# A change to a kernel

A Trainium2 kernel in raw Bass. Each change is traced through the code before it is run; then its result is given, and at the end why.

## The inputs

From the reference program:

~~~python
D_MODEL = 1024
BATCH = 1
SEQ = 128
DEPTH = 1
DEC_BATCH = 1
DEC_SEQ = 1024
PAST_LEN = 128
GRID_W = 64
D_FOURIER = 512
N_FOURIER_GROUPS = 8
FOURIER_GROUP = D_FOURIER // N_FOURIER_GROUPS
D_RWKV = D_MODEL - D_FOURIER
HEAD_SIZE = 64
N_RWKV_HEADS = D_RWKV // HEAD_SIZE
DECAY_LORA = 64
ICLR_LORA = 64
GATE_LORA = 128
D_RWKV_IN = 3 * D_RWKV + 2 * DECAY_LORA + 2 * ICLR_LORA + GATE_LORA
D_IN = D_FOURIER + D_RWKV_IN
D_FF = 2816
N_MOD = 9
RMS_EPS = 1e-6
GN_EPS = 64e-5
kernel_name = 'hybrid_fnet_rwkv7_diffusion_step'
_drawn_inputs = setup_inputs
def setup_inputs(seed: int = 0) -> dict:
    key = jax.random.key(seed)
    ks = jax.random.split(key, 32)
    f32 = jnp.float32
    def nrm(k, shape, s):
        return jax.random.normal(k, shape, f32) * s
    def unif(k, shape, lo, hi):
        return jax.random.uniform(k, shape, f32, lo, hi)
    L = DEPTH
    st_shape = (DEC_BATCH, DEPTH, N_RWKV_HEADS, HEAD_SIZE, HEAD_SIZE)
    return {
        'x_prompt': nrm(ks[0], (BATCH, SEQ, D_MODEL), 1.0),
        'x_sample': nrm(ks[1], (DEC_BATCH, DEC_SEQ, D_MODEL), 1.0),
        'state_fwd': nrm(ks[2], st_shape, 0.5),
        'state_bwd': nrm(ks[3], st_shape, 0.5),
        'c': nrm(ks[4], (DEC_BATCH, D_MODEL), 1.0),
        'c_ctx': nrm(ks[5], (D_MODEL,), 1.0),
        'w_mod': nrm(ks[6], (L, D_MODEL, N_MOD * D_MODEL), 0.5 * D_MODEL ** -0.5),
        'b_mod': nrm(ks[7], (L, N_MOD * D_MODEL), 0.02),
        'norm_g': 1.0 + nrm(ks[8], (L, 3, D_MODEL), 0.05),
        'ffn_w_gate': nrm(ks[9], (L, 2, D_MODEL, D_FF), D_MODEL ** -0.5),
        'ffn_w_up': nrm(ks[10], (L, 2, D_MODEL, D_FF), D_MODEL ** -0.5),
        'ffn_w_down': nrm(ks[11], (L, 2, D_FF, D_MODEL), D_FF ** -0.5),
        'w_in': nrm(ks[12], (L, D_MODEL, D_IN), D_MODEL ** -0.5),
        'shift_mu': unif(ks[13], (L, D_RWKV_IN), 0.2, 0.8),
        'decay_w0': unif(ks[14], (L, 2, D_RWKV), -6.0, -1.0),
        'decay_w2': nrm(ks[15], (L, 2, DECAY_LORA, D_RWKV), 0.5 * DECAY_LORA ** -0.5),
        'iclr_a0': nrm(ks[16], (L, 2, D_RWKV), 0.1),
        'iclr_a2': nrm(ks[17], (L, 2, ICLR_LORA, D_RWKV), 0.5 * ICLR_LORA ** -0.5),
        'gate_g2': nrm(ks[18], (L, GATE_LORA, D_RWKV), GATE_LORA ** -0.5),
        'k_k': 0.85 + nrm(ks[19], (L, D_RWKV), 0.05),
        'k_a': 1.0 + nrm(ks[20], (L, D_RWKV), 0.05),
        'r_k': nrm(ks[21], (L, D_RWKV), 0.1),
        'ln_x_w': 1.0 + nrm(ks[22], (L, D_RWKV), 0.05),
        'ln_x_b': nrm(ks[23], (L, D_RWKV), 0.02),
        'w_out': nrm(ks[24], (L, D_MODEL, D_MODEL), D_MODEL ** -0.5),
        'final_norm': 1.0 + nrm(ks[25], (D_MODEL,), 0.05),
    }
def setup_inputs(seed=0):
    import zlib
    import numpy as np
    out = dict(_drawn_inputs(seed))
    spreads = {}
    factors = {'state_fwd': 8.0, 'state_bwd': 8.0, 'ln_x_w': 8.0, 'ln_x_b': 34.479}
    for name, (base, spread) in spreads.items():
        noise = np.random.default_rng([zlib.crc32(name.encode()), seed]).standard_normal(out[name].shape)
        drawn = base * np.exp(spread * noise) if base else spread * noise
        out[name] = jnp.asarray(drawn.astype(out[name].dtype))
    for name, factor in factors.items():
        out[name] = (out[name] * factor).astype(out[name].dtype)
    return out
~~~

## The kernel

This version passes the check below. Parts that the changes do not touch are left out, as marked.

~~~python
from contextlib import ExitStack
from itertools import count
import numpy as np
import concourse.bass as bass
from concourse import mybir
ALU = mybir.AluOpType
ACT = mybir.ActivationFunctionType
F32 = mybir.dt.float32
F32R = mybir.dt.float32r
BF16 = mybir.dt.bfloat16
P = 128
D = 1024
# ... lines 13 to 17 left out
NC = 3
CW = T // NC
# ... lines 20 to 26 left out
HS = 64
NCH = T // HS
SCH = TS // HS
BI = 16
NZ = 15
DECAY = float(np.exp(-0.5))
RMS_EPS = 1e-6
GN_EPS = 64e-5
PRM = {}
for _name, _n in (("c", 8), ("c_ctx", 8), ("norm_g", 24), ("final_norm", 8), ("shift_mu", 15), ("w0", 8), ("a0", 8),
                  ("k_k", 4), ("k_a", 4), ("r_k", 4), ("ln_w", 4), ("ln_b", 4)):
    PRM[_name] = sum(n for _, n in PRM.values()), _n
NPRM = sum(n for _, n in PRM.values())
C_ID, C_MASK, C_ONE, C_BLK, C_CLS, C_OFF = 0, 128, 384, 512, 640, 644
# ... lines 41 to 63 left out
class Steps:
    def __init__(self, sem, names):
        self.sem, self.names, self.n = sem, list(names), 0
        self.count = {name: i + 1 for i, name in enumerate(self.names)}
        assert len(self.count) == len(self.names)
    def did(self, name, ins):
        assert self.names[self.n] == name, (self.names[self.n], name)
        self.n += 1
        ins.then_inc(self.sem, 1)
    def wait(self, eng, name):
        eng.wait_ge(self.sem, self.count[name])
# ... lines 75 to 77 left out
    def sem(self, name):
        s = self.ctx.enter_context(self.nc.semaphore(name))
        self.sems.append(s)
        return s
# ... lines 82 to 98 left out
def keep_clock(pe, sb, out, columns, n=1):
    for _ in range(n):
        pe.matmul(out[:, 0:columns], sb["cst"][:, C_ID:C_ID + P], sb["cst"][:, 0:columns], start=True, stop=True)
# ... lines 102 to 114 left out
        pe_t = Steps(pe_s, ["prm", "bias"] + [f"x{n}" for n in range(2 * NT)])
        dve_t = Steps(dve_s, ["prm", "bias"] + [f"x{n}" for n in range(0, 2 * NT, 2)])
        act_t = Steps(act_s, [f"x{n}" for n in range(1, 2 * NT, 2)])
# ... lines 118 to 163 left out
                dve_t.did("prm", dve.tensor_copy(sb["prm"][:, :], ps[:, 6, 0:NPRM]))
                pe_t.wait(dve, "bias")
                dve_t.did("bias", dve.tensor_copy(sb["bmod"][:, :], ps[:, 7, 0:NMOD * KD]))
# ... lines 167 to 179 left out
        turned, quad_copied, own, done = st.sem("turned"), st.sem("quad_copied"), st.sem("own"), st.sem("done")
# ... lines 181 to 241 left out
                steps = Steps(done, ["bias", "sc", "g", "h0", "h2"])
                steps.did("bias", dve.tensor_tensor(mod[:, :, :], mod[:, :, :],
                                                    sb["bmod"][:, :].unsqueeze(2).to_broadcast([P, NMOD * KD, 2]), ALU.add))
# ... lines 245 to 251 left out
                    last = dve.tensor_tensor(m, m, sb["prm"][:, at + i * KD:at + (i + 1) * KD].unsqueeze(2)
                                             .to_broadcast([P, KD, 2]), ALU.mult)
# ... lines 254 to 258 left out
        self.sb, self.i, self.h_hi, self.h_lo, self.inv, self.ps, self.stats, self.banks = \
            sb, i, h_hi, h_lo, inv, ps, stats, banks
        self.sq, self.nrm, self.acc = tmp
        self.final = h_lo is None
        self.pe_t = Steps(st.sem("norm_pe"), [f"{n}{c}" for c in range(NC) for n in ("sum", "wide")])
        self.act_t = Steps(st.sem("norm_act"), [
            *self.names("sq", 0, 0, KD), *self.names("sq", 1, 0, KD // 2), "sqrt0", *self.names("sq", 1, KD // 2, KD),
            *self.hi(0, 0, 3), "sqrt1", *self.hi(0, 3, KD),
            *[x for k in range(4) for x in (*self.names("sq", 2, 2 * k, 2 * k + 2), *self.hi(1, k, k + 1))],
            *self.hi(1, 4, 6), "sqrt2", *self.hi(1, 6, KD), *self.hi(2, 0, KD)])
        self.dve_t = Steps(st.sem("norm_dve"), [
            *self.names("acc", 0, 1, KD), *self.names("acc", 1, 1, KD // 2), "ms0", *self.names("acc", 1, KD // 2, KD),
            "inv0", "wide0", *self.chunk(0, 0, 2), "ms1", *self.chunk(0, 2, 4), "inv1", *self.chunk(0, 4, 5), "wide1",
            *self.chunk(0, 5, KD + 1),
            *[x for k in range(4) for x in (*self.names("acc", 2, max(1, 2 * k), 2 * k + 2), *self.chunk(1, k, k + 1))],
            *self.chunk(1, 4, 6), "ms2", *self.chunk(1, 6, 7), "inv2", *self.chunk(1, 7, 8), "wide2",
            *self.chunk(1, 8, KD + 1), *self.chunk(2, 0, KD + 1)])
    @staticmethod
    def names(name, c, first, last):
        return [f"{name}{c}_{k}" for k in range(first, last)]
# ... lines 279 to 322 left out
        inv = self.inv[:, c * NC:(c + 1) * NC]
# ... lines 324 to 354 left out
        cols = slice(c * NC, (c + 1) * NC)
# ... lines 356 to 358 left out
        inv = self.inv[:, c * NC:(c + 1) * NC]
# ... lines 360 to 365 left out
    def dve_head(self, dve):
        self.dve_sums(dve, 0, 1, KD)
        self.dve_sums(dve, 1, 1, KD // 2)
        self.dve_mean(dve, 0)
        self.dve_sums(dve, 1, KD // 2, KD)
        self.dve_inverse(dve, 0)
        self.dve_widen(dve, 0)
# ... lines 373 to 380 left out
        rstd, x = self.ps[:, self.banks[c], 0:CW], self.sb["x"]
# ... lines 382 to 410 left out
    G0, U0, G1, U1, D0, D1 = range(UNITS)
# ... lines 412 to 490 left out
                def split(g, u):
                    act.wait_ge(raw_in[u % RAW], (g * 2 + (u // RAW + 1)) * 16)
                    act.activation(w_hi[:, u, :], raw[:, u % RAW, :], ACT.Copy).then_inc(w_hi_s, 1)
# ... lines 494 to 529 left out
                def split(g, u):
                    dve.wait_ge(w_hi_s, g * UNITS + (u + 1))
                    dve.tensor_tensor(w_lo[:, u, :], raw[:, u % RAW, :], w_hi[:, u, :].bitcast(F32), ALU.subtract)\
                       .then_inc(w_lo_s, 1)
# ... lines 534 to 682 left out
                mt = Steps(mu_s, ["m0", "m1", "m2", "m3", "one", "up", "down"])
# ... lines 684 to 744 left out
        pe_t = Steps(st.sem("pe_s"), ["p0", "p1", "h"] + TOK + ["prompt", "mid"] + [f"{n}{j}" for j in range(NP) for n in "SC"])
        dve_t = Steps(st.sem("dve_s"), ["zero", "first", "e", "o"] + [n for n in TOK if n[0] == "e"] + ["mid"] +
                      [f"{n}{j}" for j in range(NP) for n in ("plus", "minus")])
        act_t = Steps(st.sem("act_s"), ["p0", "p1", "h"] + [n for n in TOK if n[0] == "o"] + ["prompt"] +
                      [f"S{j}" for j in range(NP)])
# ... lines 750 to 855 left out
        act_t = Steps(st.sem("act_s"), ["w0", "w1"] + [f"m{k}" for k in range(KD)] + [f"w{o}" for o in range(2, KD)])
        dve_t = Steps(st.sem("dve_s"), ["w0", "w1"] + [f"m{k}" for k in range(KD)] +
                      [n for o in range(KD) for n in [f"x{o}_{c}" for c in range(NC)] + [f"w{o + 2}"] * (o + 2 < KD)])
        pe_t = Steps(st.sem("pe_s"), [f"o{o}_{c}" for o in range(KD) for c in range(NC)])
# ... lines 860 to 939 left out
        self.reset = sbuf("reset", [P, T], BF16)
        self.w2, self.a2, self.g2 = sbuf("w2", [P, P]), sbuf("a2", [P, P]), sbuf("g2", [P, P])
        self.pp = sbuf("pp", [P, 10])
        self.pn = sbuf("pn", [P, 10])
        self.kk = sbuf("kk", [P, T])
        self.sq = sbuf("sq", [P, T])
        self.bonus = sbuf("bonus", [P, T])
        self.inv = sbuf("inv", [P, 2 * NT])
        self.rkv = sbuf("rkv", [P, 3, T])
        self.ar = sbuf("ar", [P, 2, 2, T])
        self.bk = sbuf("bk", [P, 2, NCH, 2, HS])
        self.gr = sbuf("gr", [P, 2, 2, NCH, 2 * HS])
        self.bt = sbuf("bt", [P, 2, NCH, P])
        self.sv = sbuf("sv", [P, 2, 2, NCH, HS])
        wt = sbuf("wt", [P, 2, 2, NCH, HS])
        self.work = sbuf("work", [P, 6144])
        self.pc = sbuf("pc", [P, 2, NCH])
        self.m = sbuf("m", [P, 2, 2, HS])
        self.mp = sbuf("mp", [P, 2, HS])
        self.m0 = sbuf("m0", [P, 2, HS])
        self.st = sbuf("st", [P, 2, HS])
# ... lines 961 to 964 left out
        self.sw, self.ai = [[w[:, n * T:(n + 1) * T] for n in (m, m + 1)] for m in (0, 2)]
        self.e1, self.e2 = [[g[:, n * T:(n + 1) * T] for n in (m, m + 1)] for m in (4, 6)]
def by_chunk(t):
    return t.rearrange("p (c n) -> p c n", c=NCH)
def reverse(t, d):
    return t[:, ::-1] if d else t
def head_sums(pe, sb, ps, x, tiles=range(NT)):
    for t in tiles:
        last = pe.matmul(ps[:, 2 * t:2 * t + 2], x[:, t * P:(t + 1) * P], sb["cst"][:, C_BLK:C_BLK + P:HS],
                         start=True, stop=True)
    return last
def spread(pe, sb, ps, wide, c):
    for t in range(NC):
        last = pe.matmul(ps[:, t * P:(t + 1) * P], wide[:, (c * NC + t) * P:(c * NC + t + 1) * P],
                         sb["cst"][:, C_ID:C_ID + P], start=True, stop=True)
    return last
# ... lines 981 to 992 stand in the diff
        self.io, self.sb, self.rw, self.zd, self.p, self.ps = io, sb, rw, zd, p, ps
# ... lines 994 to 1007 stand in the diff
        return self.rw.pn[:, PP[name]:PP[name] + 1]
    def sync(self, sp):
        rw, cols = self.rw, bass.ds(self.p * P, P)
        for n in (1, 0, 2):
            sp.dma_start(rw.rkv[:, n, :], self.zd[bass.ds(self.p + NP * n, 1), :, :].rearrange("a p t -> p (a t)"))\
              .then_inc(self.z_in[n], 16)
        for dst, name, sem in ((rw.w2, "decay_w2", self.w_in[0]), (rw.a2, "iclr_a2", self.w_in[1])):
            sp.dma_start(dst[:, :], self.io[name][0].rearrange("d i n -> (d i) n")[:, cols]).then_inc(sem, 16)
    def pe(self, pe, i):
        rw = self.rw
# ... lines 1018 to 1039 left out
    def act(self, act, i):
        rw, t = self.rw, self.act_t
        if i == 0:
            act.wait_ge(self.z_in[1], 16)
            self.dve_t.wait(act, "ka1")
            t.did("kraw", act.activation(rw.kk[:, :], rw.rkv[:, 1, :], ACT.Identity, scale=self.par("k_k")))
            t.wait(act, "kraw")
            t.did("sq", act.activation(rw.sq[:, :], rw.kk[:, :], ACT.Square))
        for name in self.act_names(i):
            if name == "sqrt":
# ... lines 1050 to 1109 stand in the diff
        lora_in, lora_s, ones = st.sem("lora_in"), st.sem("lora_s"), st.sem("ones")
        zeros, zeros_out = st.sem("zeros"), st.sem("zeros_out")
        prep = Prep(st, io, sb, rw, zd, 0, ps)
        with st.block() as block:
# ... lines 1114 to 1139 left out
            def _(dve):
                dve.memset(rw.reset[:, :], 1.0).then_inc(ones, 1)
# ... lines 1142 to 1149 stand in the diff
    inv = rw.mp[:, 0, 0:2 * NT]
    par = lambda n: rw.pp[:, PP[n]:PP[n] + 1]
    with Stage(nc) as st, nc.psum_tensor(fresh("p_ps"), [P, 8, 512], F32) as ps:
        lo, hi = ps[:, 0:3, 0:CW], ps[:, 3:6, 0:CW]
        pe_t = Steps(st.sem("pe_s"), ["mean", "gate", "var", "rstd"])
        dve_t = Steps(st.sem("dve_s"), ["y", "centre", "var", "inv", "wide", "norm", "bonus", "gate"])
        act_t = Steps(st.sem("act_s"), ["sq", "sqrt", "affine"])
# ... lines 1157 to 1200 left out
                dve_t.did("bonus", dve.tensor_tensor(y, y, rw.bonus[:, :], ALU.add))
                pe_t.wait(dve, "gate")
                dve_t.wait(dve, "bonus")
                dve_t.did("gate", dve.tensor_tensor(b3(y), hi, b3(y), ALU.mult))
# ... lines 1205 to 1208 left out
def rw_pair(nc, io, sb, rw, zd, md, nd, ud, utd, p, done, more):
    GC, NU = 3, 6
    NG, NB, LANES = NCH // GC, NCH // NU, 2 * 2 * NCH
    G1 = 2 * NG
    rows_of = [slice(HS * h, HS * h + HS) for h in range(2)]
    work, ident = rw.work, sb["cst"][:, C_ID:C_ID + P]
    rkv = rw.rkv[:, :, :].rearrange("p n t -> p (n t)")
# ... lines 1216 to 1223 left out
    at = rw.bk[:, :, :, 0, :]
    y, yb, rows = rw.y[:, :], work[:, 2 * T:3 * T], rw.kk[:, :]
    cols = lambda t, c: t[:, c * CW:(c + 1) * CW]
    norm_inv = rw.mp[:, 0, 0:2 * NT]
    par = lambda n: rw.pp[:, PP[n]:PP[n] + 1]
    order = [list(range(SCH, NCH)) + list(range(SCH)), list(range(NCH - 1, SCH - 1, -1)) + list(range(SCH - 1, -1, -1))]
    NPC = NCH - SCH
    SD = [(i, d) for i in range(NCH) for d in range(2)]
# ... lines 1232 to 1238 stand in the diff
    jobs += many("u", 0, 0, 2 * NB) + many("f", 1, 0, NB) + many("z", 1, 0, NB) + many("y", 0, 0, NB) + post("gate", NC)
    jobs += many("b", 1, 0, NG) + many("w", 1, 0, NB) + many("a", 1, 0, NB) + many("q", 1, 0, NB) + many("rkk", 0, 0, NC)
    jobs += many("x", 1, 0, NB) + many("u", 1, 0, 2 * NB) + many("y", 1, 0, NB)
    name = lambda k, d, n: f"{k}{d}_{n}"
    on_act = lambda k, d, n: k in ("n", "v", "s", "b", "a", "z", "f", "q", "y") or k == "u" and n % 2 == 0
# ... lines 1244 to 1261 stand in the diff
    act_names += act_of("u", 0) + act_of("f", 1) + act_of("z", 1) + names("affine", 0, 0, NC * done) + act_of("y", 0)
    act_names += act_of("b", 1) + act_of("a", 1) + act_of("q", 1) + act_of("u", 1) + act_of("y", 1)
    with Stage(nc) as st, nc.psum_tensor(fresh("g_ps"), [P, 8, 512], F32) as ps:
        pe_t = Steps(st.sem("pe_s"), [name(*job) for job in jobs])
        dve_t = Steps(st.sem("dve_s"), dve_names)
        act_t = Steps(st.sem("act_s"), act_names)
        pool_t = Steps(st.sem("pool_s"), ["zero", "one"])
        n_out, n_in, u_out, u_in, t_out, t_in = ([st.sem(f"{n}{d}") for d in range(2)]
# ... lines 1270 to 1280 stand in the diff
            if on_act(k, d, n):
# ... lines 1282 to 1284 left out
        with st.block() as block:
            @block.sync
            def _(sp):
# ... lines 1288 to 1318 left out
                if done:
                    pe_t.wait(sp, name("gate", 0, NC - 1))
                sp.dma_start(rw.g2[:, :], io["gate_g2"][0][:, bass.ds(p * P, P)]).then_inc(g_in, 16)
                if done:
                    dve_t.wait(sp, name("gate", 0, NC - 1))
                    sp.dma_start(md[bass.ds(p + (NP - 1), 1), :, :].rearrange("a p t -> p (a t)"), y).then_inc(y_out, 16)
                if more:
                    pe_t.wait(sp, name("x", 1, NB - 1))
                    dve_t.wait(sp, name("rkk", 0, NC - 1))
# ... lines 1328 to 1336 stand in the diff
                    sp.wait_ge(u_in[d], 16)
# ... lines 1338 to 1343 left out
            def _(pool):
                both = work[0:LANES, 2 * T + 1024:2 * T + 2048]
# ... lines 1346 to 1361 left out
            def _(pe):
# ... lines 1363 to 1368 left out
                def pair(k, d, q, count, one):
                    for j in range(count):
                        for h in range(2):
                            ins = one(ps[:, bank[k, d, 2 * q + h], :], rows_of[h], h, q * count + j, j)
                            if j == count - 1:
                                pe_t.did(name(k, d, 2 * q + h), ins)
                for n, (k, d, q) in enumerate(jobs):
# ... lines 1376 to 1437 left out
                    elif k == "y":
                        copied(pe, "x", d, q)
# ... lines 1440 to 1449 stand in the diff
                    elif k == "rstd":
                        dve_t.wait(pe, "wide")
# ... lines 1452 to 1455 left out
                for job in jobs[-8:]:
                    copied(pe, *job)
# ... lines 1458 to 1465 stand in the diff
                    spe_t.did(f"S{i}_{d}", last)
                def m_part(i, d):
# ... lines 1468 to 1500 stand in the diff
                six = out.rearrange("p (c n) -> p c n", c=NU)
                cs = slice(q * NU, (q + 1) * NU)
# ... lines 1503 to 1532 left out
            def _(dve):
                did = dve_t.did
                def ends(d):
                    act_t.wait(dve, f"P{d}")
                    did(f"pc{d}", dve.tensor_copy(rw.pc[:, d, :], rw.e1[d][:, 0 if d else HS - 1::HS]))
                def read(d):
                    start = slice(HS - 1, HS) if d else slice(0, 1)
                    here, before = (slice(0, HS - 1), slice(1, HS)) if d else (slice(1, HS), slice(0, HS - 1))
                    a, k = by_chunk(rw.ar[:, d, 0, :]), by_chunk(rw.kk[:, :])
                    did(f"first{d}", dve.tensor_copy(a[:, :, start], k[:, :, start]))
                    did(f"A{d}", dve.tensor_tensor(a[:, :, here], k[:, :, here], by_chunk(rw.e1[d])[:, :, before], ALU.mult))
                def write(d, n):
                    if n == 0:
                        act_t.wait(dve, f"iP{d}")
                    did(f"{'BK'[n]}{d}", dve.tensor_tensor(rw.bk[:, d, :, n, :], rw.bk[:, d, :, n, :], by_chunk(rw.e2[d]), ALU.mult))
                def receive(d):
                    did(f"R{d}", dve.tensor_tensor(rw.ar[:, d, 1, :], rw.rkv[:, 0, :], rw.e1[d], ALU.mult))
                def outside(d):
                    mask = sb["cst"][:, C_OFF + d * HS:C_OFF + (d + 1) * HS].unsqueeze(1).to_broadcast([P, NU, HS])
                    for q in range(NB):
                        act_t.wait(dve, name("n", d, q))
                        did(name("n", d, q), dve.tensor_tensor(
                            noff[d][:, q * NU:(q + 1) * NU, :],
                            ps[:, bank["n", d, q], 0:NU * HS].rearrange("p (c n) -> p c n", c=NU), mask, ALU.mult))
                def masked(d, q):
                    g, h = divmod(q, 2)
                    pe_t.wait(dve, name("g", d, q))
                    mask = sb["cst"][:, C_MASK + d * P:C_MASK + (d + 1) * P].unsqueeze(1).to_broadcast([P, GC, P])
                    did(name("g", d, q), dve.tensor_tensor(
                        rw.gr[:, d, h, g * GC:(g + 1) * GC, :],
                        ps[:, bank["g", d, q], 0:GC * P].rearrange("p (c n) -> p c n", c=GC), mask, ALU.mult))
                def invert(d, a, b):
                    for r in range(a, b):
# ... lines 1566 to 1573 left out
                        rows, cs = (slice(j + 1, BI), slice(0, j + 1)) if d else (slice(0, j), slice(j, BI))
# ... lines 1575 to 1583 left out
                def product(k, d):
                    for q in range(NB):
                        pe_t.wait(dve, name(k, d, q))
                        xs = x[d][:, q * NU:(q + 1) * NU, :]
                        did(name(k, d, q), dve.tensor_tensor(
                            xs, xs, ps[:, bank[k, d, q], 0:NU * HS].rearrange("p (c n) -> p c n", c=NU),
                            ALU.subtract if k == "w" else ALU.add))
# ... lines 1591 to 1617 stand in the diff
                receive(1)
                if done:
                    for c in range(NC):
                        did(name("mean", 0, c), dve.scalar_tensor_tensor(cols(y, c), out_of("mean", c), -1.0 / HS, cols(y, c),
                                                                         ALU.mult, ALU.add))
# ... lines 1623 to 1636 left out
                if done:
                    act_t.wait(dve, "sqrt")
                    did("inv", dve.reciprocal(norm_inv, norm_inv))
                    dve_t.wait(dve, "inv")
# ... lines 1641 to 1646 stand in the diff
                        act_t.wait(dve, name("affine", 0, c))
                        did(name("bonus", 0, c), dve.tensor_tensor(cols(y, c), cols(y, c), cols(rw.bonus, c), ALU.add))
                    for c in range(NC):
# ... lines 1650 to 1655 stand in the diff
                inner(1)
                if done:
                    act_t.wait(dve, name("affine", 0, NC - 1))
                did("pp", dve.tensor_copy(rw.pp[:, :], rw.pn[:, :]))
# ... lines 1660 to 1680 stand in the diff
                    for job in jobs:
                        if job[:2] == (k, d) and on_act(*job):
# ... lines 1683 to 1690 stand in the diff
                drain("s", 0)
# ... lines 1692 to 1695 left out
                if done:
                    for c in range(NC):
                        dve_t.wait(act, name("mean", 0, c))
# ... lines 1699 to 1706 left out
                if done:
                    for c in range(NC):
                        dve_t.wait(act, name("rstd", 0, c))
                        act_t.did(name("affine", 0, c), act.activation(cols(y, c), cols(y, c), ACT.Identity, bias=par("ln_b"),
                                                                       scale=par("ln_w")))
# ... lines 1712 to 1715 left out
                drain("u", 1)
# ... lines 1717 to 1736 stand in the diff
        nd, ud, utd = ([nc.dram_tensor(f"{n}_dram{d}", [P * T + HS], F32).ap() for d in range(2)] for n in ("n", "u", "ut"))
# ... lines 1738 to 1743 left out
def mixer(nc, io, sb, zd, md, xd):
    with nc.sbuf_tensor("mx_u", [P, NP, T], F32) as u:
        with nc.sbuf_tensor("h1_hi", [P, KD, T], F32R) as h_hi, nc.sbuf_tensor("h1_lo", [P, KD, T], F32R) as h_lo:
            project_stage(nc, io, sb, h_hi, h_lo, zd, u)
        fourier_stage(nc, io, sb, u, md, xd)
def out_stage(nc, io, sb, y):
    with Stage(nc) as st, nc.psum_tensor("ou_ps", [P, 8, 512], F32) as ps, nc.sbuf_tensor("ou_y", [P, 4, D], F32) as rows, \
            nc.sbuf_tensor("ou_n", [P, 3, T], F32) as tmp, nc.sbuf_tensor("ou_inv", [P, NT], F32) as inv:
# ... lines 1752 to 1795 left out
def program(nc, io, upto=99):
    with ExitStack() as ctx:
# ... lines 1798 to 1801 left out
        zd = nc.dram_tensor("z_dram", [NZ, P, T], F32).ap()
        md = nc.dram_tensor("mixed_dram", [KD, P, T], F32).ap()
        xd = nc.dram_tensor("x_dram", [KD, P, T], F32).ap()
        with nc.sbuf_tensor("x", [P, KD, T], F32) as x:
# ... lines 1806 to 1808 left out
            with nc.sbuf_tensor("h0_hi", [P, KD, T], F32R) as h_hi, nc.sbuf_tensor("h0_lo", [P, KD, T], F32R) as h_lo:
# ... lines 1810 to 1812 left out
        with nc.sbuf_tensor("x_again", [P, KD, T], F32) as x:
            sb["x"] = x
            output_stage(nc, io, sb, md, xd)
            if upto >= 3:
                with nc.sbuf_tensor("h2_hi", [P, KD, T], F32R) as h_hi, nc.sbuf_tensor("h2_lo", [P, KD, T], F32R) as h_lo:
# ... lines 1818 to 1836 left out
~~~

## The check

Each version is built for the chip and then run in the instruction-level simulator with its race detector on. The run must end, and the outputs must be finite and agree with the reference within bounds. A version can fail by a data race, a semaphore race, a deadlock, NaN or inf, wrong values, a read of memory that it has not written, or a refusal by the build. The simulator fills memory that was never written with NaN and refuses most reads of bytes that still belong to an earlier tile.

## Change 1, to the kernel above

~~~diff
--- before.py
+++ after.py
@@ -981,12 +981,14 @@
 def widen(eng, wide, inv):
     return eng.tensor_copy(wide.rearrange("p (u n) -> p u n", n=HS), inv[:, :].unsqueeze(2).to_broadcast([P, 2 * NT, HS]))
 PP = {n: i for i, n in enumerate(("w0_0", "w0_1", "a0_0", "a0_1", "k_k", "k_a", "r_k", "ln_w", "ln_b", "one_ka"))}
-PREP_PE = {1: ("ss_0", "a0_0"), 2: ("ss_1", "a0_1"), 3: ("ss_2", "a0_2"), 4: ("a1_0", ), 5: ("a1_1", ), 6: ("a1_2", ),
-           7: ("kk_0", ), 8: ("kk_1", ), 9: ("kk_2", ), 10: ("w0_0", ), 11: ("w0_1", ), 12: ("w0_2", ),
-           13: ("w1_0", ), 14: ("w1_1", ), 15: ("w1_2", )}
-PREP_ACT = {4: ("sqrt", ), 5: ("kda0", ), 7: ("kda1", )}
-PREP_DVE = {1: ("ss_0", ), 2: ("ss_1", ), 3: ("ss_2", ), 5: ("inv", "wide"), 6: ("kd0", ), 8: ("kk_0", "kd1"), 9: ("kk_1", ),
-            10: ("kk_2", ), 11: ("ak0", ), 12: ("ak1", ), 13: ("kds", ), 14: ("rkk", ), 15: ("scan0", ), 16: ("scan1", )}
+PREP_PE = {0: ("a0_0", ), 1: ("a0_1", ), 2: ("ss_0", "ss_1"), 3: ("ss_2", ), 4: ("a0_2", ), 5: ("w0_0", ), 6: ("w0_1", ),
+           7: ("kk_0", ), 8: ("kk_1", ), 9: ("kk_2", ), 10: ("w0_2", ), 11: ("a1_0", ), 12: ("a1_1", ), 13: ("a1_2", ),
+           14: ("w1_0", ), 15: ("w1_1", ), 16: ("w1_2", )}
+PREP_ACT = {2: ("kda0_0", ), 3: ("kda0_1", ), 4: ("sqrt", ), 6: ("kda0_2", ), 13: ("kda1_0", ), 14: ("kda1_1", ), 15: ("kda1_2", )}
+PREP_DVE = {3: (("ss_0", "ss_1"), ("kd0_0", )), 4: (("ss_2", ), ("kd0_1", )), 5: ((), ("inv", )), 6: (("wide", ), ()),
+            7: (("kd0_2", ), ("scan0_0", )), 8: (("kk_0", ), ("scan0_1", )), 9: (("kk_1", ), ()), 10: (("kk_2", ), ("ak0_0", )),
+            11: (("ak0_1", ), ("scan0_2", )), 12: (("ak0_2", ), ()), 13: (("ak1_0", ), ()), 14: (("kd1_0", ), ("ak1_1", )),
+            15: (("kd1_1", ), ("ak1_2", )), 16: (("kd1_2", ), ("scan1_0", )), 17: (("scan1_1", ), ("scan1_2", ))}
 class Prep:
     ITEMS = [name for i in sorted(PREP_PE) for name in PREP_PE[i]]
     def __init__(self, st, io, sb, rw, zd, p, ps):
@@ -994,14 +996,14 @@
         self.z_in, self.w_in = [st.sem(f"z_in{n}") for n in range(3)], [st.sem(f"w_in{n}") for n in range(2)]
         self.pe_t = Steps(st.sem("prep_pe"), self.ITEMS)
         self.act_t = Steps(st.sem("prep_act"), ["kraw", "sq"] + [x for i in range(NCH) for x in self.act_names(i)])
-        self.dve_t = Steps(st.sem("prep_dve"), ["pn", "ka1"] + [x for i in range(NCH) for x in self.dve_names(i)])
+        self.dve_t = Steps(st.sem("prep_dve"), ["pn", "ka1"] + [x for i in range(NCH) for slot in range(2) for x in self.dve_names(i, slot)])
     def items(self, i):
         return list(PREP_PE.get(i, ()))
     def act_names(self, i):
         out = [x for x in self.items(i) if x[0] in "wa"]
         return out + list(PREP_ACT.get(i, ()))
-    def dve_names(self, i):
-        return list(PREP_DVE.get(i, ()))
+    def dve_names(self, i, slot):
+        return list(PREP_DVE.get(i, ((), ()))[slot])
     def of(self, name):
         return (self.act_t if name[0] in "wa" else self.dve_t)
     def par(self, name):
@@ -1050,60 +1052,54 @@
                 self.dve_t.wait(act, "ss_2")
                 t.did(name, act.activation(rw.inv[:, :], rw.inv[:, :], ACT.Sqrt))
             elif name.startswith("kda"):
-                d = int(name[-1])
-                t.wait(act, f"a{d}_{NC - 1}")
-                t.did(name, act.activation(rw.bk[:, d, :, 1, :], by_chunk(rw.ai[d]), ACT.Identity, bias=self.par("one_ka"),
-                                           scale=self.par("k_a")))
+                d, c = int(name[3]), int(name[-1])
+                cs = slice(c * NCH // NC, (c + 1) * NCH // NC)
+                t.wait(act, f"a{d}_{c}")
+                t.did(name, act.activation(rw.bk[:, d, cs, 1, :], by_chunk(rw.ai[d])[:, cs], ACT.Identity,
+                                           bias=self.par("one_ka"), scale=self.par("k_a")))
             else:
                 d, c = int(name[1]), int(name[-1])
                 self.pe_t.wait(act, name)
                 dst = (rw.sw if name[0] == "w" else rw.ai)[d]
                 t.did(name, act.activation(dst[:, c * CW:(c + 1) * CW], self.ps[:, self.ITEMS.index(name) % 2, 0:CW],
                                            ACT.Sigmoid, bias=self.par(f"{name[0]}0_{d}")))
-    def dve(self, dve, i):
+    def dve_head(self, dve):
+        at, t = PRM["w0"][0], self.dve_t
+        t.did("pn", dve.tensor_copy(
+            self.rw.pn[:, 0:9].unsqueeze(2),
+            self.sb["prm"][:, at:at + 36].rearrange("p (n f) -> p n f", f=4)[:, :, bass.ds(self.p, 1)]))
+        t.wait(dve, "pn")
+        t.did("ka1", dve.tensor_scalar(self.par("one_ka"), self.par("k_a"), -1.0, 1.0, ALU.mult, ALU.add))
+    def dve(self, dve, i, slot):
         rw, t = self.rw, self.dve_t
-        if i == 0:
-            at = PRM["w0"][0]
-            t.did("pn", dve.tensor_copy(
-                rw.pn[:, 0:9].unsqueeze(2),
-                self.sb["prm"][:, at:at + 36].rearrange("p (n f) -> p n f", f=4)[:, :, bass.ds(self.p, 1)]))
-            t.wait(dve, "pn")
-            t.did("ka1", dve.tensor_scalar(self.par("one_ka"), self.par("k_a"), -1.0, 1.0, ALU.mult, ALU.add))
-        for name in self.dve_names(i):
-            d = int(name[-1]) if name[-1].isdigit() else None
-            if name.startswith("ss"):
+        for name in self.dve_names(i, slot):
+            kind, c = name.split("_") if "_" in name else (name, "0")
+            c, d = int(c), int(kind[-1]) if kind[-1].isdigit() else None
+            cols, cs = slice(c * CW, (c + 1) * CW), slice(c * NCH // NC, (c + 1) * NCH // NC)
+            if kind == "ss":
                 self.pe_t.wait(dve, name)
-                cols = slice(d * 2 * NC, (d + 1) * 2 * NC)
-                ins = dve.tensor_scalar(rw.inv[:, cols], self.ps[:, self.ITEMS.index(name) % 2, cols], 1e-24, None, ALU.max)
-            elif name == "inv":
+                six = slice(c * 2 * NC, (c + 1) * 2 * NC)
+                ins = dve.tensor_scalar(rw.inv[:, six], self.ps[:, self.ITEMS.index(name) % 2, six], 1e-24, None, ALU.max)
+            elif kind == "inv":
                 self.act_t.wait(dve, "sqrt")
                 ins = dve.reciprocal(rw.inv[:, :], rw.inv[:, :])
-            elif name == "wide":
+            elif kind == "wide":
                 t.wait(dve, "inv")
                 ins = widen(dve, rw.sq[:, :], rw.inv)
-            elif name.startswith("kk_"):
+            elif kind == "kk":
                 self.pe_t.wait(dve, name)
-                cols = slice(d * CW, (d + 1) * CW)
                 ins = dve.tensor_tensor(rw.kk[:, cols], self.ps[:, self.ITEMS.index(name) % 2, 0:CW], rw.kk[:, cols], ALU.mult)
-            elif name.startswith("kd") and d is not None:
-                self.act_t.wait(dve, f"kda{d}")
-                ins = dve.tensor_tensor(rw.bk[:, d, :, 1, :], rw.bk[:, d, :, 1, :], by_chunk(rw.rkv[:, 1, :]), ALU.mult)
-            elif name.startswith("ak"):
-                t.wait(dve, f"kk_{NC - 1}")
-                self.act_t.wait(dve, f"a{d}_{NC - 1}")
-                ins = dve.tensor_tensor(rw.bk[:, d, :, 0, :], by_chunk(rw.ai[d]), by_chunk(rw.kk[:, :]), ALU.mult)
-            elif name.startswith("scan"):
-                t.wait(dve, f"ak{d}")
-                self.act_t.wait(dve, f"w{d}_{NC - 1}")
-                ins = dve.tensor_tensor_scan(reverse(rw.ai[d], d), rw.reset[:, :], reverse(rw.sw[d], d), 0.0, ALU.mult, ALU.add)
-            elif name == "kds":
-                t.wait(dve, "kd1")
-                dve.wait_ge(self.z_in[0], 16)
-                self.pe_t.wait(dve, f"kk_{NC - 1}")
-                ins = dve.tensor_tensor(by_chunk(rw.sq[:, :]), rw.bk[:, 0, :, 1, :], rw.bk[:, 1, :, 1, :], ALU.add)
+            elif kind[:2] == "kd":
+                self.act_t.wait(dve, f"kda{d}_{c}")
+                ins = dve.tensor_tensor(rw.bk[:, d, cs, 1, :], rw.bk[:, d, cs, 1, :], by_chunk(rw.rkv[:, 1, :])[:, cs], ALU.mult)
+            elif kind[:2] == "ak":
+                t.wait(dve, f"kk_{c}")
+                self.act_t.wait(dve, f"a{d}_{c}")
+                ins = dve.tensor_tensor(rw.bk[:, d, cs, 0, :], by_chunk(rw.ai[d])[:, cs], by_chunk(rw.kk[:, :])[:, cs], ALU.mult)
             else:
-                t.wait(dve, "kds")
-                ins = dve.scalar_tensor_tensor(rw.sq[:, :], rw.sq[:, :], self.par("r_k"), rw.rkv[:, 0, :], ALU.mult, ALU.mult)
+                self.act_t.wait(dve, f"w{d}_{c}")
+                ins = dve.tensor_tensor_scan(reverse(rw.sw[d][:, cols], d), rw.reset[:, 0:CW], reverse(rw.sw[d][:, cols], d), 0.0,
+                                             ALU.mult, ALU.add)
             t.did(name, ins)
 def rw_first(nc, io, sb, rw, zd, cleared):
     with Stage(nc) as st, nc.psum_tensor(fresh("f_ps"), [P, 2, 512], F32) as ps:
@@ -1142,8 +1138,10 @@
                 dve.wait_ge(ones, 1)
                 dve.memset(rw.reset[:, ::HS], 0.0).then_inc(ones, 1)
                 dve.wait_ge(ones, 2)
+                prep.dve_head(dve)
                 for i in range(NCH):
-                    prep.dve(dve, i)
+                    for slot in range(2):
+                        prep.dve(dve, i, slot)
 def rw_last(nc, sb, rw, md, p):
     y, yb, wide, c2 = rw.y[:, :], rw.work[:, 2 * T:3 * T], rw.work[:, 0:T], rw.work[:, T:2 * T]
     b3 = lambda t: t.rearrange("p (c n) -> p c n", c=NC)
@@ -1232,7 +1230,7 @@
     old = lambda i, d: rw.m0[:, d, :] if i == NPC else rw.m[:, i % 2, d, :]
     many = lambda k, d, a, b: [(k, d, q) for q in range(a, b)]
     post = lambda k, n: many(k, 0, 0, n) if done else []
-    jobs = many("n", 0, 0, NB) + many("g", 0, 0, 8) + many("n", 1, 0, NB) + many("g", 0, 8, G1) + many("v", 0, 0, NG)
+    jobs = many("n", 0, 0, NB) + many("n", 1, 0, NB) + many("g", 0, 0, G1) + many("v", 0, 0, NG)
     jobs += [("s", 0, 0)] + many("b", 0, 0, NG) + many("a", 0, 0, NB) + many("z", 0, 0, NB) + post("mean", NC)
     jobs += many("f", 0, 0, NB) + many("g", 1, 0, 2) + many("w", 0, 0, NB) + many("g", 1, 2, 6) + many("q", 0, 0, NB)
     jobs += post("var", 1) + many("g", 1, 6, 10) + many("x", 0, 0, NB) + many("g", 1, 10, G1) + post("rstd", NC)
@@ -1244,18 +1242,18 @@
     on_dve = lambda k, d, n: k in ("n", "g", "w", "x", "mean", "var", "rstd", "gate", "rkk") or k == "u" and n % 2 == 1
     names = lambda k, d, a, b: [name(*job) for job in many(k, d, a, b)]
     inv_of = lambda d, a, b: [f"{k}{d}_{r}" for r in range(a, b) for k in ("times", "minus")]
-    share = [(BI - 1) * n // 8 for n in range(9)]
+    share = [(BI - 1) * n // 4 for n in range(5)]
     act_of = lambda k, d: [name(*job) for job in jobs if job[:2] == (k, d) and on_act(*job)]
     odd = lambda d: [name("u", d, n) for n in range(1, 2 * NB, 2)]
-    dve_names = ["y"] * done + ["pc0", "first0", "A0", "B0", "K0", "R0"] + names("n", 0, 0, NB) + ["pc1", "first1", "A1", "B1"]
-    dve_names += names("g", 0, 0, 4)
-    for n in range(8):
-        dve_names += inv_of(0, share[n], share[n + 1]) + [name("g", 0, 4 + n)]
-    dve_names += ["t0"] + names("n", 1, 0, NB) + inv_of(1, 0, BI - 1) + ["t1", "K1", "R1"]
+    dve_names = ["y"] * done + ["pc0", "first0", "A0", "B0", "pc1", "first1", "A1", "B1", "K0", "R0"]
+    dve_names += names("n", 0, 0, NB) + names("n", 1, 0, NB) + names("g", 0, 0, 8)
+    for n in range(4):
+        dve_names += inv_of(0, share[n], share[n + 1]) + [name("g", 0, 8 + n)]
+    dve_names += ["t0"] + inv_of(1, 0, BI - 1) + ["t1", "K1", "R1"]
     dve_names += names("mean", 0, 0, NC * done) + names("g", 1, 0, 2) + names("w", 0, 0, NB) + names("g", 1, 2, 6)
     dve_names += names("var", 0, 0, done) + names("g", 1, 6, 10) + names("x", 0, 0, NB) + names("g", 1, 10, G1)
-    dve_names += ["inv", "wide"] * done + names("rstd", 0, 0, NC * done) + odd(0) + names("bonus", 0, 0, NC * done)
-    dve_names += names("gate", 0, 0, NC * done) + names("w", 1, 0, NB) + names("rkk", 0, 0, NC) + names("x", 1, 0, NB) + odd(1)
+    dve_names += ["inv", "wide"] * done + names("rstd", 0, 0, NC * done) + ["rk0"] + odd(0) + names("bonus", 0, 0, NC * done)
+    dve_names += names("gate", 0, 0, NC * done) + names("w", 1, 0, NB) + ["rk1"] + names("rkk", 0, 0, NC) + names("x", 1, 0, NB) + odd(1)
     dve_names += ["pp"]
     act_names = ["P0", "iP0", "P1", "iP1"] + act_of("n", 0) + act_of("n", 1) + act_of("v", 0) + act_of("s", 0) + act_of("b", 0)
     act_names += act_of("a", 0) + act_of("z", 0) + act_of("f", 0) + names("sq", 0, 0, NC * done) + act_of("q", 0) + ["sqrt"] * done
@@ -1270,11 +1268,11 @@
                                                  for n in ("n_out", "n_in", "u_out", "u_in", "t_out", "t_in"))
         y_out, s_in, g_in, out_s = st.sem("y_out"), st.sem("s_in"), st.sem("g_in"), st.sem("out_s")
         bank = {job: n % 8 for n, job in enumerate(jobs)}
-        spe_t = Steps(st.sem("spe_s"), [x for i in range(NCH) for x in (f"S{i}_0", f"S{i}_1", f"M{i}_0", f"M{i}_1", f"Y{i}_0", f"Y{i}_1")]
-                      + ["st0", "st1"])
+        spe_t = Steps(st.sem("spe_s"), [x for i in range(NCH) for x in (f"S{i}_0", f"S{i}_1", *[f"Y{i - 1}"] * (i > 0), f"M{i}_0", f"M{i}_1",
+                                                                  *["st"] * (i == NPC + 1))] + [f"Y{NCH - 1}"])
         sdve_t = Steps(st.sem("sdve_s"), ["zero"] + [x for i in range(NCH) for x in
                                                      [f"S{i}_0", f"S{i}_1"] + [f"M{i}_0", f"M{i}_1"]])
-        sact_t = Steps(st.sem("sact_s"), [f"Y{i}_{d}" for i, d in SD] + ["st0", "st1"])
+        sact_t = Steps(st.sem("sact_s"), [x for i in range(NCH) for x in [f"Y{i}"] + ["st"] * (i == NPC)])
         spool_t = Steps(st.sem("spool_s"), [f"mp{i}_{d}" for i, d in SD])
         prep = Prep(st, io, sb, rw, zd, p + 1, ps[:, 6:8, :]) if more else None
         def copied(eng, k, d, n):
@@ -1328,9 +1326,9 @@
                     prep.sync(sp)
                     for sem in prep.z_in + prep.w_in:
                         sp.wait_ge(sem, 16)
+                sact_t.wait(sp, "st")
                 for d, key in enumerate(("state_f", "state_b")):
-                    sact_t.wait(sp, f"st{d}")
-                    sp.dma_start(io[key][0, 0, bass.ds(p * 2, 2), :, :].rearrange("h v k -> (h v) k"), rw.mp[:, d, :])\
+                    sp.dma_start(io[key][0, 0, bass.ds(p * 2, 2), :, :].rearrange("h v k -> (h v) k"), rw.m0[:, d, :])\
                       .then_inc(out_s, 16)
                 for d in range(2):
                     sp.wait_ge(t_in[d], 16)
@@ -1440,10 +1438,10 @@
                         copied(pe, "a", d, q)
                         last = heads(out, q, lambda rows, h, c: at[rows, d, c, :], lambda rows, h, c: x[d][rows, c, :])
                     elif k in ("mean", "rkk"):
-                        if k == "mean":
-                            dve_t.wait(pe, "y")
-                        last = pe.matmul(out[:, 0:CW], sb["cst"][:, C_BLK:C_BLK + P], cols(y if k == "mean" else rw.sq, q),
-                                         start=True, stop=True)
+                        dve_t.wait(pe, "y" if k == "mean" else "rk1")
+                        for x_ in (y, ) if k == "mean" else (rw.sq, rw.kk):
+                            last = pe.matmul(out[:, 0:CW], sb["cst"][:, C_BLK:C_BLK + P], cols(x_, q),
+                                             start=x_ is not rw.kk, stop=x_ is not rw.sq)
                     elif k == "var":
                         act_t.wait(pe, name("sq", 0, NC - 1))
                         last = head_sums(pe, sb, out, rows)
@@ -1458,8 +1456,6 @@
                 def s_part(i, d):
                     c = order[d][i]
                     sdve_t.wait(pe, f"M{i - 1}_{d}" if i else "zero")
-                    if i:
-                        sact_t.wait(pe, f"Y{i - 1}_{d}")
                     for h in range(2):
                         last = pe.matmul(ps[0:HS, 2 * d + h, 0:HS], rw.ar[rows_of[h], d, 0, c * HS:(c + 1) * HS],
                                          old(i, d)[rows_of[h]], start=True, stop=True)
@@ -1468,33 +1464,43 @@
                     c = order[d][i]
                     sdve_t.wait(pe, f"S{i}_{d}")
                     for h in range(2):
-                        last = pe.matmul(ps[rows_of[h], 4 + d, 0:HS], rw.bt[:, d, c, HS * h:HS * h + HS],
+                        last = pe.matmul(ps[rows_of[h], 4, d * HS:(d + 1) * HS], rw.bt[:, d, c, HS * h:HS * h + HS],
                                          rw.sv[:, d, h, c, :], start=True, stop=True)
                     spe_t.did(f"M{i}_{d}", last)
-                def y_part(i, d):
-                    c = order[d][i]
-                    for h in range(2):
-                        pe.matmul(ps[rows_of[h], 2 * d + h, HS:2 * HS], rw.sv[:, d, h, c, :], rw.gr[:, d, h, c, HS:2 * HS],
-                                  start=True, stop=False)
-                    for h in range(2):
-                        last = pe.matmul(ps[rows_of[h], 2 * d + h, HS:2 * HS], old(i, d)[rows_of[h]],
-                                         rw.ar[rows_of[h], d, 1, c * HS:(c + 1) * HS], start=False, stop=True)
-                    spe_t.did(f"Y{i}_{d}", last)
+                def y_part(i):
+                    if i >= 2:
+                        sact_t.wait(pe, f"Y{i - 2}")
+                    out = lambda d, h: ps[rows_of[h], 5, (i % 2 * 2 + d) * HS:(i % 2 * 2 + d + 1) * HS]
+                    for d in range(2):
+                        c = order[d][i]
+                        for h in range(2):
+                            pe.matmul(out(d, h), old(i, d)[rows_of[h]], rw.ar[rows_of[h], d, 1, c * HS:(c + 1) * HS],
+                                      start=True, stop=False)
+                    for d in range(2):
+                        c = order[d][i]
+                        for h in range(2):
+                            last = pe.matmul(out(d, h), rw.sv[:, d, h, c, :], rw.gr[:, d, h, c, HS:2 * HS], start=False, stop=True)
+                    spe_t.did(f"Y{i}", last)
                 for i in range(NCH):
                     for d in range(2):
                         s_part(i, d)
-                    keep_clock(pe, sb, ps[:, 4, P:3 * P], 2 * P, 2 if i < 4 else 1)
-                    for part in (m_part, y_part):
-                        for d in range(2):
-                            part(i, d)
-                    if more:
+                    if i:
+                        y_part(i - 1)
+                    else:
+                        keep_clock(pe, sb, ps[:, 4, P:3 * P], 2 * P, 2)
+                    for d in range(2):
+                        m_part(i, d)
+                    if i == NPC + 1:
+                        for h in range(2):
+                            for d in range(2):
+                                last = pe.matmul(ps[rows_of[h], 5, 2 * P + d * HS:2 * P + (d + 1) * HS], rw.st[rows_of[h], d, :],
+                                                 ident[rows_of[h], rows_of[h]], start=True, stop=True)
+                        spe_t.did("st", last)
+                    if more and prep.items(i):
                         prep.pe(pe, i)
-                for d in range(2):
-                    sact_t.wait(pe, f"Y{NCH - 1}_{d}")
-                    for h in range(2):
-                        last = pe.matmul(ps[rows_of[h], 2 * d + h, HS:2 * HS], rw.st[rows_of[h], d, :],
-                                         ident[rows_of[h], rows_of[h]], start=True, stop=True)
-                    spe_t.did(f"st{d}", last)
+                    else:
+                        keep_clock(pe, sb, ps[:, 4, P:3 * P], 2 * P)
+                y_part(NCH - 1)
             def finish(eng, tr, k, d, q, copy, neg):
                 pe_t.wait(eng, name(k, d, q))
                 out = ps[:, bank[k, d, q], 0:GC * P]
@@ -1591,27 +1597,32 @@
                 def out_of(k, c):
                     pe_t.wait(dve, name(k, 0, c))
                     return ps[:, bank[k, 0, c], 0:CW]
+                def both(d):
+                    if d == 1 and done:
+                        pe_t.wait(dve, name("rstd", 0, NC - 1))
+                    dve_t.wait(dve, f"R{d}")
+                    did(f"rk{d}", dve.scalar_tensor_tensor(by_chunk((rw.sq, rw.kk)[d][:, :]), by_chunk(rw.ar[:, d, 1, :]),
+                                                           rw.pn[:, PP["r_k"]:PP["r_k"] + 1], rw.bk[:, d, :, 1, :],
+                                                           ALU.mult, ALU.mult))
                 def inner(d):
                     for q in range(1, 2 * NB, 2):
                         finish(dve, dve_t, "u", d, q, dve.tensor_copy, lambda o, i: dve.tensor_scalar(o, i, -1.0, None, ALU.mult))
                 if done:
                     did("y", dve.tensor_tensor(y, y, yb, ALU.add))
-                ends(0)
-                read(0)
-                write(0, 0)
+                for d in range(2):
+                    ends(d)
+                    read(d)
+                    write(d, 0)
                 write(0, 1)
                 receive(0)
-                outside(0)
-                ends(1)
-                read(1)
-                write(1, 0)
+                for d in range(2):
+                    outside(d)
+                for n in range(8):
+                    masked(0, n)
                 for n in range(4):
-                    masked(0, n)
-                for n in range(8):
                     invert(0, share[n], share[n + 1])
-                    masked(0, 4 + n)
+                    masked(0, 8 + n)
                 turn(0)
-                outside(1)
                 invert(1, 0, BI - 1)
                 turn(1)
                 write(1, 1)
@@ -1641,6 +1652,7 @@
                     did("wide", widen(dve, rows, norm_inv))
                     for c in range(NC):
                         did(name("rstd", 0, c), dve.tensor_tensor(cols(y, c), out_of("rstd", c), cols(y, c), ALU.mult))
+                both(0)
                 inner(0)
                 if done:
                     for c in range(NC):
@@ -1650,6 +1662,7 @@
                         dve_t.wait(dve, name("bonus", 0, c))
                         did(name("gate", 0, c), dve.tensor_tensor(cols(y, c), out_of("gate", c), cols(y, c), ALU.mult))
                 product("w", 1)
+                both(1)
                 for c in range(NC):
                     did(name("rkk", 0, c), dve.tensor_tensor(cols(rw.bonus, c), out_of("rkk", c), cols(rw.rkv[:, 2, :], c), ALU.mult))
                 product("x", 1)
@@ -1660,21 +1673,24 @@
                 sdve_t.did("zero", dve.memset(rw.m[:, 0, :, :], 0.0))
                 if more:
                     dve_t.wait(dve, "pp")
+                    prep.dve_head(dve)
                 for i in range(NCH):
                     for d in range(2):
                         c = order[d][i]
                         spe_t.wait(dve, f"S{i}_{d}")
                         sdve_t.did(f"S{i}_{d}", dve.tensor_tensor(rw.sv[0:HS, d, :, c, :], ps[0:HS, 2 * d:2 * d + 2, 0:HS],
                                                                   rw.gr[0:HS, d, :, c, 0:HS], ALU.add))
+                    if more:
+                        prep.dve(dve, i, 0)
                     for d in range(2):
                         c = order[d][i]
                         new = rw.st[:, d, :] if i == NPC - 1 else rw.m[:, (i + 1) % 2, d, :]
                         spe_t.wait(dve, f"M{i}_{d}")
                         spool_t.wait(dve, f"mp{i}_{d}")
-                        sdve_t.did(f"M{i}_{d}", dve.scalar_tensor_tensor(new, ps[:, 4 + d, 0:HS], rw.pc[:, d, c:c + 1],
+                        sdve_t.did(f"M{i}_{d}", dve.scalar_tensor_tensor(new, ps[:, 4, d * HS:(d + 1) * HS], rw.pc[:, d, c:c + 1],
                                                                         rw.mp[:, d, :], ALU.mult, ALU.add))
                     if more:
-                        prep.dve(dve, i)
+                        prep.dve(dve, i, 1)
             @block.scalar
             def _(act):
                 def drain(k, d):
@@ -1683,8 +1699,8 @@
                             finish(act, act_t, *job, lambda o, i: act.activation(o, i, ACT.Copy),
                                    lambda o, i: act.activation(o, i, ACT.Copy, scale=-1.0))
                 for d in range(2):
-                    act_t.did(f"P{d}", act.activation(rw.e1[d], rw.ai[d], ACT.Exp, scale=-DECAY))
-                    act_t.did(f"iP{d}", act.activation(rw.e2[d], rw.ai[d], ACT.Exp, scale=DECAY))
+                    act_t.did(f"P{d}", act.activation(rw.e1[d], rw.sw[d], ACT.Exp, scale=-DECAY))
+                    act_t.did(f"iP{d}", act.activation(rw.e2[d], rw.sw[d], ACT.Exp, scale=DECAY))
                 drain("n", 0)
                 drain("n", 1)
                 drain("v", 0)
@@ -1717,20 +1733,21 @@
                 drain("y", 1)
                 if done:
                     act.wait_ge(y_out, 16)
-                for i, d in SD:
-                    c = order[d][i]
-                    spe_t.wait(act, f"Y{i}_{d}")
-                    for h in range(2):
-                        last = act.activation((y, yb)[d][rows_of[h], c * HS:(c + 1) * HS], ps[rows_of[h], 2 * d + h, HS:2 * HS], ACT.Copy)
-                    sact_t.did(f"Y{i}_{d}", last)
-                    if more and d:
-                        prep.act(act, i)
-                for d in range(2):
-                    spe_t.wait(act, f"st{d}")
-                    sdve_t.wait(act, f"M{NCH - 1}_{d}")
-                    for h in range(2):
-                        last = act.activation(rw.mp[rows_of[h], d, :], ps[rows_of[h], 2 * d + h, HS:2 * HS], ACT.Copy)
-                    sact_t.did(f"st{d}", last)
+                if more:
+                    prep.act(act, 0)
+                for i in range(NCH):
+                    spe_t.wait(act, f"Y{i}")
+                    for d in range(2):
+                        c = order[d][i]
+                        last = act.activation((y, yb)[d][:, c * HS:(c + 1) * HS], ps[:, 5, (i % 2 * 2 + d) * HS:(i % 2 * 2 + d + 1) * HS], ACT.Copy)
+                    sact_t.did(f"Y{i}", last)
+                    if i == NPC:
+                        spe_t.wait(act, "st")
+                        for d in range(2):
+                            last = act.activation(rw.m0[:, d, :], ps[:, 5, 2 * P + d * HS:2 * P + (d + 1) * HS], ACT.Copy)
+                        sact_t.did("st", last)
+                    if more and i + 1 < NCH:
+                        prep.act(act, i + 1)
 def rwkv(nc, io, sb, zd, md):
     with ExitStack() as ctx:
         rw = Rwkv(nc, ctx)
~~~

### Trace

1. Hunks in order.
- `PREP_*`: new schedule; `kd`, `ak`, `scan`, `kda` split per column third; `kds`, `rkk` dropped; two DVE slots per trip.
- `Prep.__init__`, `dve_names`: `prep_dve` names follow the slots.
- `Prep.act`: `kda{d}_{c}` on chunks `cs`.
- `Prep.dve`: `dve_head` split off; scan now in place on `rw.sw`.
- `rw_first`: calls `dve_head` and both slots.
- `jobs`, `dve_names`: `n1` moved ahead of `g0`; `rk0`, `rk1` added.
- `spe_t`, `sact_t`: one `Y{i}` per trip, one `st`.
- SP: state output read from `rw.m0`.
- PE `rkk`: two accumulating matmuls, `rw.sq` then `rw.kk`.
- `s_part`: wait on `sact_t` `Y` removed.
- `m_part`: bank `4 + d` becomes bank 4, columns `d*HS`.
- `y_part`: moves to bank 5, four groups; `st` to bank 5, columns 256:384.
- DVE: `both(d)`, reordered head, `M` read from bank 4.
- ACT: exponentials from `rw.sw`; `Y` and `st` copies from bank 5.

2. Sizes. The scan covers `rw.reset[:, 0:CW]`, `widen` gives `2*NT*HS = T`, the sequences are 128 + 1024, so T = 1152, CW = 384, NCH = 18, SCH = 16, NPC = 2, NT = 9. `cs` is 6 chunks = 384 columns, equal to `cols`. With GC = 3, NG = 6, G1 = 12, NB = 3.

3. Name lists against code.
- `spe_t` per trip: S0, S1, `Y{i-1}`, M0, M1, `st` at i = 3. The PE loop emits exactly that, and `y_part(NCH - 1)` last.
- `sact_t`: Y0, Y1, Y2, st, Y3, as in the ACT loop.
- `dve_names`: pc0, first0, A0, B0, pc1, first1, A1, B1, K0, R0, n0, n1, g0_0..7, four rounds of inversion with g0_8..11, t0. This matches the new body; g0 has 12 entries.
- `prep.act(act, 0)` then `i + 1` up to 17 visits 0..17 in order.
The `did` asserts hold.

4. Stage entry. Does DVE read bank 4 or 5 before the main jobs are drained? PE does `for job in jobs[-8:]: copied(pe, *job)` before the loop, so all eight banks are free. With the new DVE order, `outside(0)` waits ACT `n0_*`, which needs PE `n0`, which needs A0/B0, issued earlier on DVE. PE `n1` needs A1/B1, now also ahead of `outside`. No cycle there; the PE waits themselves are left out.

5. Bank 4, trip 0. PE order: S0_0, S0_1, `keep_clock` into `ps[:, 4, P:3 * P]`, then
 - `m_part(0, 0)`: waits `S0_0` of DVE, writes `ps[rows_of[h], 4, 0:64]` for h = 0, 1 (all four quadrants), increments `M0_0`.
 - `m_part(0, 1)`: waits only `sdve_t.wait(pe, f"S{i}_{d}")` = `S0_1`, writes `ps[rows_of[h], 4, 64:128]`.
DVE order: S0_0, S0_1, prep slot 0 (empty at i = 0), then `spe_t.wait(dve, "M0_0")`, `spool_t.wait(dve, "mp0_0")`, and a read of `ps[:, 4, 0:64]`.
Is that read ordered against the PE write of M0_1? PE's wait is met by DVE `S0_1`, which comes before the read on DVE; DVE's wait is met by `M0_0`, which comes before the write on PE. Neither side waits on the other. The Trainium skill, PSUM — Partial Sum Buffer, states that two engines on one bank and quadrant collide even at disjoint columns, and that guards go by bank and quadrant, not address. In the old code the two directions had banks 4 and 5. This is an unordered same-bank pair, present in every trip 0..17.

6. Bank 4, `keep_clock` after the M parts. At i = 0 with `more`, `prep.items(0)` is `a0_0`, so prep runs; at i = 17, and on every trip of the last pair, `keep_clock` writes columns 128:384 of bank 4 with no wait, right after `M{i}_1` is issued, while DVE reads columns 0:128 for M{i}_0 and M{i}_1. The old `keep_clock` sat after `s_part`, behind the waits on `M{i-1}_d`, which kept it clear of those reads. A second unordered pair on bank 4.

7. Bank 5, engines. ACT copies `Y{i}` from columns `(i % 2 * 2 + d) * HS` after `spe_t.wait(act, f"Y{i}")`. PE's next write, `y_part(i + 1)`, waits only `Y{i - 1}` of ACT (`if i >= 2: sact_t.wait(pe, f"Y{i - 2}")`). So `y_part(1)` writes columns 128:256 with no wait on ACT's read of columns 0:128 for Y0. An indirect order through DVE would need a DVE wait on `sact_t`; the printed loop has none. The `st` matmuls at i = 3 (columns 256:384) follow `Y2` on PE and overlap ACT's Y2 copy the same way. A third conflict, first reachable in trip 2.

8. Bank 5, written-bits. `y_part(0)` issues:
 - d=0,h=0 `start=True`, partitions 0-63, columns 0:64;
 - d=0,h=1 `start=True`, partitions 64-127, columns 0:64;
 - d=1,h=0 `start=True`, partitions 0-63, columns 64:128;
 - d=1,h=1 likewise on 64-127.
The same page says a start clears the bits over the whole bank on the quadrants written. The third and fourth matmuls therefore clear the bits of columns 0:64. The second pass, `start=False` on `out(0, h)`, finds them clear and overwrites: direction 0 loses the `old·ar` term. Direction 1 accumulates properly. The result is finite and wrong (state inputs are scaled by 8, and later chunks carry a non-zero state), or a refusal of the interleaved groups. It first occurs in trip 1, after step 5.

9. Removed wait in `s_part`. Banks 0-3 no longer hold Y, so ACT does not read them. DVE's read `S{i-1}_d` precedes its `M{i-1}_d`, which PE waits for; both are DVE reads already signalled in count order. `y_part(i-1)` reads `old(i-1, d)`, overwritten by DVE `M{i}_d`, which waits PE `M{i}_d`, issued after `y_part(i-1)`; matmuls complete in order. Closed.

10. `st` and `rw.m0`. `rw.st` is written by DVE M1_d; PE's `s_part(2, d)` waited on it. `rw.m0` is `old(2, d)`, read by `s_part(2)` and `y_part(2)`, both before `st` on PE; ACT overwrites it after `spe_t.wait(act, "st")`. Pool's read of `m0` for `mp2_d` precedes DVE M2_d, which `s_part(3)` waits for. SP reads after `sact_t` `st`. The reload of `m0` in the next pair is left out.

11. `both(d)`. `ar[:,d,1]` = r·e1 and `bk[:,d,:,1]` = k·e2, so the product is r·r_k·kd up to rounding, since e1·e2 = 1. `rk1` waits `R1`, which follows `K1`, and PE `rstd` for the last read of `rw.kk`. `rw.pn` still holds pair p, as `dve_head` runs after the wait on `pp`. PE waits `rk1`, which covers `rk0`. Each `rkk` job is one closed group in its own bank. Sound on the printed lines.

12. Scan. The reset pattern has period 64 and each third holds six whole chunks, reversed or not, so per-third scans equal the full one; `P`/`iP` now read `rw.sw`. `ak0_1` waits `kk_1` and `a0_1`; `kd` waits its `kda`. Whether the in-place scan is accepted, the Trainium skill does not say. `Prep.pe` is left out, so a cycle among prep waits cannot be traced fully.

13. Weighing. The bank-4 pair of step 5 lacks an ordering edge on every schedule and is met in trip 0 of the first pair; steps 6 and 7 add more of the same kind. The overwritten accumulation of step 8 is also certain, but arises in trip 1 and would show only as values at the end, or as a stop after the first conflict. The forecast is a PSUM bank conflict reported as a data race, with wrong values as the fallback if conflicts are tracked by address alone.

Verdict before the run: it fails with a data race (chance of passing: 3 in 100).

### Result

The version failed with a data race.

~~~text
PsumBankConflict: PSUM bank conflict (core 0): DVE READ(g_ps1) and the earlier PE WRITE(g_ps1) both use PSUM bank 4, partitions 0-31, and nothing orders them: the earlier instruction is PE instruction #7337 and engine DVE is only synchronized with PE instructions through #7336.
Prior Instruction I-5627 :  PE Matmult wait:S[sdve_s]>=3 out=[dt.float32@g_ps1_set+2112:[[4096, 64], [1, 64]]] in=[dt.float32@rw_sv_set+3392:[[4608, 128], [1, 64]], dt.float32@rw_bt_set+4480:[[4608, 128], [1, 64]]] start_tensor_calc=True stop_tensor_calc=True tile_size=(128, 64) tile_position=(0, 0) 
Current Instruction I-6325 : DVE TensorScalarPtr wait:S[spool_s]>=1 out=[dt.float32@rw_m_set+128:[[256, 128], [1, 64]]] in=[dt.float32@g_ps1_set+2048:[[4096, 128], [1, 64]], dt.float32@rw_pc_set+16:[[36, 128], [1, 1]], dt.float32@rw_mp_set:[[128, 128], [1, 64]]] op0=AluOpType.mult reverse0=False op1=AluOpType.add reverse1=False apply_transpose=False is_tensor_scalar_addr=False is_scalar_tensor_tensor=True is_tensor_tensor_scan=False negate_second_output=False  update:S[sdve_s]++1
~~~

## Trying a fix

Step 5 found this fault: PE #7337 is M0_1, writing bank 4 from offset 2112, while DVE's M0_0 read at 2048 is ordered only through #7336, M0_0. DVE must wait for both M groups. Steps 6, 7 and 8 name the neighbouring faults, also mended.

~~~diff
--- before.py
+++ after.py
@@ -1469,6 +1469,6 @@
                     spe_t.did(f"M{i}_{d}", last)
                 def y_part(i):
-                    if i >= 2:
-                        sact_t.wait(pe, f"Y{i - 2}")
+                    if i:
+                        sact_t.wait(pe, "st" if i == NPC + 1 else f"Y{i - 1}")
                     out = lambda d, h: ps[rows_of[h], 5, (i % 2 * 2 + d) * HS:(i % 2 * 2 + d + 1) * HS]
                     for d in range(2):
@@ -1477,6 +1477,4 @@
                             pe.matmul(out(d, h), old(i, d)[rows_of[h]], rw.ar[rows_of[h], d, 1, c * HS:(c + 1) * HS],
                                       start=True, stop=False)
-                    for d in range(2):
-                        c = order[d][i]
                         for h in range(2):
                             last = pe.matmul(out(d, h), rw.sv[:, d, h, c, :], rw.gr[:, d, h, c, HS:2 * HS], start=False, stop=True)
@@ -1492,4 +1490,5 @@
                         m_part(i, d)
                     if i == NPC + 1:
+                        sact_t.wait(pe, f"Y{NPC}")
                         for h in range(2):
                             for d in range(2):
@@ -1500,5 +1499,5 @@
                         prep.pe(pe, i)
                     else:
-                        keep_clock(pe, sb, ps[:, 4, P:3 * P], 2 * P)
+                        keep_clock(pe, sb, ps[:, 0, P:3 * P], 2 * P)
                 y_part(NCH - 1)
             def finish(eng, tr, k, d, q, copy, neg):
@@ -1686,5 +1685,5 @@
                         c = order[d][i]
                         new = rw.st[:, d, :] if i == NPC - 1 else rw.m[:, (i + 1) % 2, d, :]
-                        spe_t.wait(dve, f"M{i}_{d}")
+                        spe_t.wait(dve, f"M{i}_1")
                         spool_t.wait(dve, f"mp{i}_{d}")
                         sdve_t.did(f"M{i}_{d}", dve.scalar_tensor_tensor(new, ps[:, 4, d * HS:(d + 1) * HS], rw.pc[:, d, c:c + 1],
~~~

DVE reads bank 4 only after M{i}_1; the late keep_clock writes bank 0, whose DVE read m_part already awaited. Bank 5 is rewritten only after ACT's previous copy, or st copy, and each direction's groups close before the next start. ACT needs only earlier trips for those copies, so no cycle shows. The likely remaining risk is the left-out prep code and buffer aliases, or a fault elsewhere that this stop hid. Chance of passing: 77 in 100.

The patched version passed the check.

The run confirms that the five hunks together pass; it proves none of them alone, and the patched version was not run on a chip. The patch cures the fault. It gives up DVE's `M{i}_0` update beside `m_part(i, 1)`, and `y_part` beside ACT's previous copy. A single signal after `m_part(i, 1)` would also do. "ACT needs only earlier trips" is false: the `Y2` copy awaited before `st` follows matmuls of trip 3 itself.

## Why change 1 failed

The rule comes from the Trainium skill, PSUM — Partial Sum Buffer: two engines on one bank and quadrant collide even at disjoint columns, so every write to that bank and quadrant must be ordered either before the read or after it. Before the change each direction had its own bank, `4 + d`, so a signal per direction was enough.

On a chip an overlap would raise a collision error with status 1004 and can corrupt the read (not run).

The trace in hindsight. Step 5 decided it and named the reported pair. The partition steps 4608 and 36 in the message confirm NCH = 18 from step 2.

Step 7, "would need a DVE wait on `sact_t`": DVE's `self.act_t.wait(dve, f"kda{d}_{c}")` also waits on ACT work behind the `Y` copies, but first in trip 3, too late for `y_part(1)`.

Steps 8 and 13 place the loss in trip 1: the term overwritten there is zero, since `old(0, d)` is the memset `rw.m`; a nonzero loss is first possible in `y_part(1)`, trip 2 (not run).

Steps 4, 10 and 12 rested on left-out lines; "first pair" in step 13 is only likely. The patched version keeps the in-place scan and the prep schedule, so the simulator accepts both.

To carry over. When two results move from separate PSUM banks into different columns of one bank, check that every write to that bank and quadrant, filler matmuls included, is either covered by the reader's wait or itself ordered after the read.
